# A change to a kernel

A Trainium2 kernel in raw Bass. Each change is traced through the code before it is run; then its result is given, and at the end why.

## The inputs

From the reference program:

~~~python
D_MODEL = 1024
BATCH = 1
SEQ = 1024
DEPTH = 1
CTX_LEN = 256
GRID_W = 64
CHUNK = 128
RET_HEADS = 4
RET_QK_DIM = 128
RET_V_DIM = 128
RET_WIDTH = RET_HEADS * RET_V_DIM
GMLP_GROUPS = 4
GMLP_GROUP_DIM = 128
GMLP_WIDTH = GMLP_GROUPS * GMLP_GROUP_DIM
MIX_WIDTH = RET_WIDTH + GMLP_WIDTH
IN_COLS = 4 * RET_WIDTH + 2 * GMLP_WIDTH
D_FF = 2816
N_MOD = 9
ROPE_BASE = 10000.0
EPS = 1e-6
kernel_name = "hybrid_retention_gmlp_macaron_dit"
_drawn_inputs = setup_inputs
def setup_inputs(seed: int = 0) -> dict:
    key = jax.random.key(seed)
    ks = jax.random.split(key, 20)
    f32 = jnp.float32
    nrm = lambda k, s, sc: jax.random.normal(k, s, f32) * sc
    base_rate = np.log(-np.log(1.0 - 2.0 ** (-5.0 - np.arange(RET_HEADS)))).astype(np.float32)
    ret_decay = jnp.asarray(base_rate)[None, None, :] + nrm(ks[12], (DEPTH, 2, RET_HEADS), 0.05)
    return {
        "x": nrm(ks[0], (BATCH, SEQ, D_MODEL), 1.0),
        "c": nrm(ks[1], (BATCH, D_MODEL), 1.0),
        "ctx": nrm(ks[2], (BATCH, CTX_LEN, D_MODEL), 1.0),
        "c_ctx": nrm(ks[3], (D_MODEL,), 1.0),
        "w_ada": nrm(ks[4], (DEPTH, D_MODEL, N_MOD * D_MODEL), 0.02),
        "b_ada": nrm(ks[5], (DEPTH, N_MOD * D_MODEL), 0.02),
        "norm_g": 1.0 + nrm(ks[6], (DEPTH, 3, D_MODEL), 0.02),
        "ffn1_w1": nrm(ks[7], (DEPTH, D_MODEL, 2 * D_FF), D_MODEL ** -0.5),
        "ffn1_w2": nrm(ks[8], (DEPTH, D_FF, D_MODEL), D_FF ** -0.5),
        "w_in": nrm(ks[9], (DEPTH, D_MODEL, IN_COLS), D_MODEL ** -0.5),
        "ret_decay": ret_decay,
        "gmlp_ws": nrm(ks[10], (DEPTH, GMLP_GROUPS, CHUNK, CHUNK), 0.5 * CHUNK ** -0.5),
        "gmlp_bs": 1.0 + nrm(ks[11], (DEPTH, GMLP_GROUPS, CHUNK), 0.02),
        "w_out": nrm(ks[13], (DEPTH, MIX_WIDTH, D_MODEL), MIX_WIDTH ** -0.5),
        "ffn2_w1": nrm(ks[14], (DEPTH, D_MODEL, 2 * D_FF), D_MODEL ** -0.5),
        "ffn2_w2": nrm(ks[15], (DEPTH, D_FF, D_MODEL), D_FF ** -0.5),
        "final_g": 1.0 + nrm(ks[16], (D_MODEL,), 0.02),
    }
def setup_inputs(seed=0):
    import zlib
    import numpy as np
    out = dict(_drawn_inputs(seed))
    spreads = {}
    factors = {}
    for name, (base, spread) in spreads.items():
        noise = np.random.default_rng([zlib.crc32(name.encode()), seed]).standard_normal(out[name].shape)
        drawn = base * np.exp(spread * noise) if base else spread * noise
        out[name] = __import__('jax').numpy.asarray(drawn.astype(out[name].dtype))
    for name, factor in factors.items():
        out[name] = (out[name] * factor).astype(out[name].dtype)
    return out
~~~

## The kernel

This version passes the check below. Parts that the changes do not touch are left out, as marked.

~~~python
from collections import namedtuple
from contextlib import ExitStack
import numpy as np
import concourse.bass as bass
from concourse import mybir
ALU = mybir.AluOpType
ACT = mybir.ActivationFunctionType
F32 = mybir.dt.float32
F32R = mybir.dt.float32r
P = 128
D = 1024
KT = D // P
SEQ, CTX = 1024, 256
# ... lines 14 to 19 left out
TB = 512
# ... lines 21 to 38 left out
BLOCKS = [(1, 0, CTX), (0, 0, TB), (0, TB, TB)]
# ... lines 40 to 42 left out
ADA_DVE = (3,)
ADA_PE = tuple(n for n in range(8) if n not in ADA_DVE)
ADA_SPLIT = (6, 7)
ADA_CTX = 20
ADA_PAIR = 14
ADA_SUMS = (5, 6, 5, 5) + (6, 5, 5, 5) * 3
ADA_FIRST_ADDS = {1: 1, 4: 2, 7: 3, 9: 4, 12: 5}
NRING = 6
ADA_PERIODS = {14 + i: ADA_CTX + i for i in range(8)}
ADA_STEPS = tuple(range(ADA_CTX + 8, N_ADA))
NM = 7
A0, B_, A1, D_ = 0, 1, 7, 6
HALF = NF // 2
STEPS = NM * HALF
NSLOT = 6
CTX_OPERANDS = 2 * NF
MAJOR = 4
SUMS = 4 * HALF
ORDER = (0, 1, 2, 3, 4, 6, 5)
Y_BANKS, Z_BANKS = (2, 3, 4, 5), (0, 1, 6, 7)
COLUMN_STEPS = ((26, 8, ADA_STEPS[:2]), (70, 24, ADA_STEPS[2:5]))
EVICT = ((0, 1), (0, 1), (0, 0), (1, 0), (1, 0), (0, 0), (1, 1))
DIRECT = (2, 3, 4, 5)
SLOT1 = (0, 1, 4, 2, 3, 5, 6)
ORDER1 = (0, 1, 6, 2, 3, 4, 5)
def mixer_fills():
    fills, late = [], []
    for i, (kind, a, p) in enumerate(MIX_UNITS):
        if kind == "ctx":
            fills.append((i, a, p, 0))
        elif kind == "out":
            fills += [(i, "out", a, 2 * p + t) for t in range(2)]
        elif a in ("v", "vg"):
            fills += [(i, a, p, j) for j in range(4)]
            if a == "v":
                if p == 0:
                    fills += [(i, "state0", d, 0) for d in range(2)]
                h = 2 * p
                head = lambda h, *names: [(i, name, h, j) for name in names for j in range(2)]
                fills += head(h, "kt", "score", "uf", "ub", "o") + head(h + 1, "kt", "score")
                fills += [(i, "ysum", h, 0)] + head(h + 1, "uf", "ub") + head(h, "yscale") + head(h + 1, "o")
                late = [[(i + 1, "ysum", h + 1, 0)], [(i + 1, "yscale", h + 1, j) for j in range(2)]]
        else:
            for n in range(4):
                t, tb = (n % 2, n // 2) if (a, p) in (("k", 0), ("u", 1)) else (n // 2, n % 2)
                fills.append((i, a, 2 * p + t, tb))
                if a == "u":
                    fills.append((i, "mixed", 2 * p + t, tb))
                if late:
                    fills += late.pop(0)
    return fills
FILLS = mixer_fills()
FILL = {(name, a, b): n for n, (_, name, a, b) in enumerate(FILLS)}
LAST_FILL = [max(n for n, f in enumerate(FILLS) if f[0] == i and f[1] in (a, kind)) for i, (kind, a, _) in enumerate(MIX_UNITS)]
FIRST_FILL = [min(n for n, f in enumerate(FILLS) if f[0] == i) for i in range(len(MIX_UNITS))]
SCALED = {p: [(1, 2 * (p - 11) + k) for k in range(2)] for p in range(11, 15)}
SCALED.update({p: [(2, 4 * (p - 16) + k) for k in range(4)] for p in (16, 17)})
TOKENS = {15: [(1, k) for k in range(4)], 16: [(1, k) for k in range(4, 8)], 17: [(2, k) for k in range(4)],
          18: [(2, k) for k in range(4, 8)]}
Block = namedtuple("Block", ("wraw wsum wh wl m p1 u2 u3 c11 c12 c22 g2 g1 fp fyd"))
def ada_sums_done(p):
    return sum(ADA_SUMS[:max(0, p + 1)])
def ada_units_done(p):
    return 8 + 2 * (ada_sums_done(p) // ADA_PAIR)
def sums_place(j):
    return ((j + 1) // 2 % 2, (j + 1) % 2) if j else (0, 0)
def sums_count(a):
    return min(a, ADA_CTX - 1) - 8 + len(ADA_DVE) + 1 + 2 * max(0, a - ADA_CTX + 1)
def latent_load_count(a):
    return 16 * (3 + (a - ADA_CTX) // 2 + 1)
def layer(nc, x, ctx, c2, ada_units, w_units, w2_units, b_ada, norm_g, final_g, decay, ws, bs, cosine, sine, consts, powers, ident, out):
    stack = ExitStack()
    spill = nc.dram_tensor("ctx_stream", (P, KT, CTX), F32, kind="Internal").ap()
    def scratch(name, n, width):
        return [nc.dram_tensor(f"{name}{f}", (n, P, width), F32, kind="Internal").ap() for f in range(2)]
    gated_dram = scratch("gated", NF, SEQ)
    first_sum_dram = scratch("first_gated_sum", HALF, TB)
    gated_sum_dram = scratch("gated_sums", HALF, 3 * TB)
    weight_sum_dram = scratch("down_weight_sums", HALF, 4 * TB)
    with stack:
        def at(name, shape, dt, offset):
            return nc.alloc_sbuf_tensor_at(name, shape, dt, offset=offset)
        R = 256
        top = [R + 78080]
        def keep(name, shape, dt):
            n = 4 * int(np.prod(shape[1:]))
            n += -n % 32
            top[0] += n
            return at(name, shape, dt, top[0] - n)
        HIGHS = top[0]
        HH = keep("HH", [P, KT, SEQ], F32R)
        LOWS = top[0]
        HL = keep("HL", [P, KT, SEQ], F32R)
        W = top[0]
        WR = keep("WR", [P, 2, KT, UC], F32)
        WH = keep("WH", [P, 2, KT, UC], F32R)
        WL = keep("WL", [P, 2, KT, UC], F32R)
        MODS = keep("MODS", [P, NMOD * KT, 2], F32)
        BA = keep("BA", [P, NMOD * KT, 2], F32)
        GAIN = keep("GAIN", [P, 3, KT, 2], F32)
        GATE = keep("GATE", [P, 3, KT, 2], F32)
        NG = keep("NG", [P, 3, KT], F32)
        FG = keep("FG", [P, KT], F32)
        ID = keep("ID", [P, P], F32)
        ONES = keep("ONES", [P, P], F32)
        CIN = keep("CIN", [P, KT, 2], F32)
        CS = keep("CS", [P, KT, 2], F32)
        MS = keep("MS", [P, 32], F32)
        RS = keep("RS", [P, 32], F32)
        NEGH = keep("NEGH", [P, 32], F32)
        LG = keep("LG", [P, 8], F32)
        IDX = keep("IDX", [P, Z_END], F32)
        Z = keep("Z", [P, 8, Z_END], F32)
        X = keep("X", [P, KT, SEQ], F32)
        XC = at("XC", [P, KT, CTX], F32, R - 64)
        HCH = at("HCH", [P, KT, CTX], F32R, R + 8192 - 64)
        HCL = at("HCL", [P, KT, CTX], F32R, R + 16384 - 64)
        AWP = [at(f"AWP{j}", [P, 2, KT, UC], F32, (HIGHS, LOWS)[j // 2] + 16384 * (j % 2)) for j in range(4)]
        AW = [AWP[j // 2][:, j % 2] for j in range(8)]
        AS = at("AS", [P, 2, 2, 2, UC], F32, R + 24576)
        ROWS = at("ROWS", [4, 2, UC], F32, R + 42496)
        AWL = {n: at(f"AWL{n}", [P, KT, UC], F32R, LOWS + 8192 * (n % 4)) for n in ADA_SPLIT}
# ... lines 165 to 174 stand in the diff
        PR = at("PR", [P, 2, CTX], F32, R + 73920)
        PRL = at("PRL", [P, 2, CTX], F32R, R + 73920)
# ... lines 177 to 185 stand in the diff
            for b in (1, 2):
                NB[place, b] = (SQ_LATER, LATER)
        HF = {0: [at(f"HF0_{n}", [P, CTX], F32, R + 16384 + 1024 * n) for n in range(KT)],
              1: [at(f"HF1_{n}", [P, TB], F32, R + 69632 + 2048 * n) for n in range(4)]}
        KF = at("KF", [P, 2, SEQ], F32, R)
        QF = at("QF", [P, 2, SEQ], F32, R + 8192)
        V = at("V", [P, NCH, UC], F32, R + 16384)
        KZ = [at(f"KZ{d}", [P, NCH, P], F32, R + 24576 + 4096 * d) for d in range(2)]
        PM = at("PM", [P, NCH, P], F32, R + 32768)
        XI = at("XI", [P, 8, P], F32, R + 36864)
        RET = at("RET", [P, HEADS, SEQ], F32, R + 40960)
        KC = at("KC", [P, 2, 2, HEADS, P], F32, R + 40960)
        VC = at("VC", [P, 2, HEADS * P], F32, R + 49152)
        CST = at("CST", [P, C_END], F32, R + 53248)
        DT = at("DT", [P, 2, P], F32, R + 55872)
        COS = at("COS", [P, SEQ], F32, R + 57344)
        SIN = at("SIN", [P, SEQ], F32, R + 61440)
        V2 = at("V2", [P, NCH, UC], F32, R + 57344)
        DM = at("DM", [P, HEADS, P], F32, R + 65536)
        TMP = at("TMP", [P, 2, TB], F32, R + 69632)
        S0 = at("S0", [P, 2, HEADS, P], F32, R + 73728)
        GM = at("GM", [P, GROUPS, SEQ], F32, R)
        MIXD = at("MIXD", [P, 2, TB], F32, R + 24576)
        GU = at("GU", [P, 2, TB], F32, R + 28672)
        WST = at("WST", [P, GROUPS, P], F32, R + 32768)
        BB = at("BB", [P, GROUPS, P], F32, R + 34816)
        BST = at("BST", [P, 16, 6], F32, R + 67584)
        MV = at("MV", [P, 16, 2], F32, R + 67584 + 384)
        ST = at("ST", [P, 3, 4, P], F32, W + 8192)
        SG1 = at("SG1", [P, TB], F32, W + 14336)
        HB = [at(f"HB{q}", [P, SEQ], F32, W + o) for q, o in enumerate((16384, 24576))]
        U2 = at("U2", [P, TB], F32, W + 20480)
        U5 = at("U5", [P, TB], F32, W + 22528)
        WB = at("WB", [P, 5, TB], F32, W + 28672)
        TBF = at("TBF", [P, 3, TB], F32, W + 38912)
        AWB = at("AWB", [P, KT, UC], F32, W + 28672)
        ASB = at("ASB", [P, 2, UC], F32, W + 36864)
        WVH = at("WVH", [P, NM, 4, P], F32R, R + 49152)
        WVL = at("WVL", [P, NM, 4, P], F32R, R + 63488)
        B11, B12 = at("B11", [P, 4, TB], F32, R), at("B12", [P, 4, TB], F32, R + 8192)
        B21, B22 = at("B21", [P, 4, TB], F32, R + 16384), at("B22", [P, 4, TB], F32, R + 40960)
        V2H, V2L = at("V2H", [P, 4, TB], F32R, R + 24576), at("V2L", [P, 4, TB], F32R, R + 40960)
        V3H, V3L = at("V3H", [P, 4, TB], F32R, R), at("V3L", [P, 4, TB], F32R, R + 8192)
        V4H, V4L = at("V4H", [P, 4, TB], F32R, R + 32768), at("V4L", [P, 4, TB], F32R, R + 16384)
        RAW1 = at("RAW1", [P, KT, UC], F32, R + 32768)
        HHF, HLF = at("HHF", [P, KT, SEQ], F32, HIGHS), at("HLF", [P, KT, SEQ], F32, LOWS)
        SLOTS = []
        for j, o in enumerate((24576, 40960, 49152)):
            SLOTS.append((at(f"DRAW{j}", [P, 2, TB], F32, R + o)[:, :, :], at(f"DLOW{j}", [P, 2, TB], F32R, R + o)[:, :, :],
                          at(f"DHIGH{j}", [P, 2, TB], F32R, R + o + 4096)[:, :, :]))
        for k in (0, 2, 4):
            SLOTS.append((HLF[:, k:k + 2, TB:SEQ], HL[:, k:k + 2, TB:SEQ], HH[:, k:k + 2, TB:SEQ]))
        SQT = [HHF, HLF]
        OUT = [at(f"OUT{b}", [P, KT, TB], F32, o) for b, o in enumerate((R, R + 40960))]
        PS = [stack.enter_context(nc.psum_tensor(f"PS{b}", [P, 512], F32)) for b in range(8)]
        ST_BANK, RB_BANK = PS[6], PS[7]
        sem = lambda name: stack.enter_context(nc.semaphore(name))
        s_c = sem("c_loaded")
        s_const = sem("const_loaded")
        s_cst = sem("decay_consts_loaded")
        s_rope = sem("rope_loaded")
        s_gw = sem("gmlp_weights_loaded")
        s_x = [sem(f"x_loaded{b}") for b in range(3)]
        s_first = [sem(f"ada_loaded{j}") for j in range(8)]
        s_adv = sem("ada_sums_ready")
        s_raw = [sem(f"unit_loaded{s}") for s in range(2)]
        s_hi = sem("unit_high_done")
        s_half = sem("first_unit_low_half_done")
        s_lo = [sem(f"unit_low_done{s}") for s in range(2)]
        s_w2raw = [sem(f"ctx_down_unit_loaded{s}") for s in range(2)]
        s_cs = sem("silu_c_ready")
        s_ada = sem("ada_product_ready")
        s_awh = sem("ada_high_done")
        s_awl = sem("ada_low_done")
        s_rows = sem("ada_rows_copied")
        s_asum = sem("ada_sum_chain")
        s_as0 = sem("ada_first_product_done")
        s_col = sem("ada_columns_ready")
        s_mods = sem("mods_done")
        s_coef = sem("coefficients_ready")
# ... lines 266 to 271 left out
        s_rb = sem("norm_scale_ready")
        s_xm = sem("scaled_done")
# ... lines 274 to 349 left out
        J = {key: j for j, key in enumerate(NORMS)}
# ... lines 351 to 421 left out
        def streams(b):
            return (XCB, HCHB, HCLB) if b == 0 else (X, HH, HL)
        block = stack.enter_context(nc.Block())
        @block.sync
        def _(sp):
# ... lines 427 to 479 left out
            def feed_forward(f, at_step):
# ... lines 481 to 520 left out
                def load_step(s):
# ... lines 522 to 532 left out
                    for a, src in enumerate(step_sources(f, s)):
# ... lines 534 to 615 left out
        def _(pool):
# ... lines 617 to 640 left out
            def feed_forward(f):
# ... lines 642 to 679 left out
                if f:
                    for n, slot in enumerate(DIRECT):
# ... lines 682 to 741 left out
            for n, (i, name, a, b) in enumerate(FILLS):
# ... lines 743 to 779 left out
        def _(act):
# ... lines 781 to 832 left out
            def ctx_product_high(p):
                act.wait_ge(s_prod, p + 1)
                act.activation(PRH[:, p % 2, :], PR[:, p % 2, :], ACT.Copy).then_inc(s_rh, 1)
            high(0, 16)
            first_adds(0)
            for p in range(NF):
# ... lines 839 to 841 left out
                act.activation(PR[:, p % 2, :], PS[p % 2][:, 0:CTX], ACT.Silu).then_inc(s_silu, 1)
# ... lines 843 to 1063 left out
            for n, (i, name, a, b) in enumerate(FILLS):
# ... lines 1065 to 1110 left out
                if (name, a, b) == ("out", 1, 4):
                    act.wait_ge(BS[1].wraw, 16)
                    for n, slot in enumerate(DIRECT):
# ... lines 1114 to 1135 left out
        def _(dve):
# ... lines 1137 to 1141 left out
            link(dve.memset(ONES[:, :], 1.0))
# ... lines 1143 to 1321 left out
            def ctx_down_low(p):
# ... lines 1323 to 1326 left out
                dve.tensor_tensor(PRL[:, p % 2, :], PR[:, p % 2, :], PRH[:, p % 2, :].bitcast(F32),
                                  ALU.subtract).then_inc(s_rl, 1)
            for p in range(NF):
# ... lines 1330 to 1373 left out
                dve.tensor_tensor(PR[:, p % 2, :], PR[:, p % 2, :], PS[p % 2][:, CTX:2 * CTX], ALU.mult).then_inc(s_prod, 1)
            ctx_down_low(NF - 1)
            def feed_forward(f, at_step):
# ... lines 1377 to 1501 left out
                else:
                    dve.wait_ge(s_yb, NF)
                    dve.wait_ge(s_x[0], 32)
                    for k in range(KT):
                        xv, c = XCB[:, k, :], k % 2 * CTX
                        dve.scalar_tensor_tensor(xv, PS[2 + k // 2][:, c:c + CTX], GATE[:, 0, k, 1:2], xv,
# ... lines 1508 to 1545 left out
            def mixer_opening(s):
# ... lines 1547 to 1559 left out
                if s == 34:
                    dve.wait_ge(s_rb, J[1, 0] + 1)
                    for k in range(KT):
                        dve.tensor_tensor(XC[:, k, :], XC[:, k, :], scale_bank(1, 0)[:, 0:CTX], ALU.mult).then_inc(s_xm, 1)
# ... lines 1564 to 1643 left out
            for n, (i, name, a, b) in enumerate(FILLS):
# ... lines 1645 to 1762 left out
        def _(pe):
# ... lines 1764 to 1767 left out
            def norm_sum(place, b):
# ... lines 1769 to 1772 left out
                for c in range(n // P):
                    ins = pe.matmul(ST_BANK[:, c:c + 1], acc[:, c * P:(c + 1) * P], ONES[:, 0:1], start=True, stop=True)
                ins.then_inc(s_st, 1)
            def norm_scale(place, b):
# ... lines 1777 to 1779 left out
                earlier = [i for i, key in enumerate(NORMS[:j]) if scale_bank(*key) is bank]
# ... lines 1781 to 1793 left out
            def ctx_columns(n, j):
                pe.wait_ge(s_adv, j + 1)
                r, u = sums_place(j)
                for c in range(4):
                    t, v = c // 2, c % 2
                    ins = pe.matmul(PS[6][:, 16 + 4 * (n % 4) + c:17 + 4 * (n % 4) + c],
                                    AS[:, r, v, u, t * P:(t + 1) * P], ONES[:, 0:1], start=True, stop=True)
                ins.then_inc(s_col, 1)
            def latent_columns(a):
                _, acc, bank = latent_places(a)
                pe.wait_ge(s_adv, sums_count(a))
                for t in range(2):
                    c = 16 + 2 * (a % 8) + t
                    ins = pe.matmul(bank[:, c:c + 1], acc[:, t * P:(t + 1) * P], ONES[:, 0:1], start=True, stop=True)
# ... lines 1808 to 1850 left out
            def ctx_gate_up(p):
# ... lines 1852 to 1858 left out
                for half in range(2):
                    cols = slice(half * P, (half + 1) * P)
                    for k in range(KT):
# ... lines 1862 to 1865 left out
                        ins = mm3(bank[:, half * CTX:(half + 1) * CTX], WH[:, slot, k, cols], WL[:, slot, k, cols],
                                  HCHB[:, k, :], HCLB[:, k, :], k == 0, k == KT - 1)
                ins.then_inc(s_gu, 1)
            def ctx_down(p):
                pe.wait_ge(s_rl, 2 * p + 2)
                for d in range(KT):
                    dst = PS[2 + d // 2][:, d % 2 * CTX:(d % 2 + 1) * CTX]
                    wh, wl = (t[p % 2][:, d * P:(d + 1) * P] for t in (W2H, W2L))
                    pe.matmul(dst, wh, PRH[:, p % 2, :], start=p == 0 and d % 2 == 0, stop=False, skip_group_check=True)
                    pe.matmul(dst, wh, PRL[:, p % 2, :], start=False, stop=False, skip_group_check=True)
                    ins = pe.matmul(dst, wl, PRH[:, p % 2, :], start=False, stop=p == NF - 1, skip_group_check=True)
# ... lines 1877 to 1893 left out
            def square_sum(t, k, ready, first=False):
                pe.wait_ge(*ready)
                for c in range(4):
                    ins = pe.matmul(ST_BANK[:, c:c + 1], SQT[t][:, k, c * P:(c + 1) * P], ONES[:, 0:1],
# ... lines 1898 to 2060 left out
            for n, (i, name, a, b) in enumerate(FILLS):
# ... lines 2062 to 2147 left out
                elif name == "ysum":
                    for j in range(2):
                        pe.wait_ge(*release(FILL["o", a, j]))
                    for c in range(NCH):
                        ins = pe.matmul(ps[:, c:c + 1], KF[:, hh, c * P:(c + 1) * P], ONES[:, 0:1], start=True, stop=True)
# ... lines 2153 to 2193 left out
def _tables():
# ... lines 2195 to 2210 left out
    for n, v in enumerate((CHUNK - 1 - p, p, CTX - 1 - p, CTX - 1 - P - p, p, P + p, CHUNK + 0 * p)):
        powers[:, n] = v
    return (np.concatenate([cosine, cosine]), np.concatenate([sine, -sine]), c, powers, np.eye(P, dtype=np.float32))
def kernel(x, c, ctx, c_ctx, w_ada, b_ada, norm_g, ffn1_w1, ffn1_w2, w_in, ret_decay,
# ... lines 2215 to 2224 left out
    for i, (kind, part, p) in enumerate(MIX_UNITS):
# ... lines 2226 to 2252 left out
~~~

## The check

Each version is built for the chip and then run in the instruction-level simulator with its race detector on. The run must end, and the outputs must be finite and agree with the reference within bounds. A version can fail by a data race, a semaphore race, a deadlock, NaN or inf, wrong values, a read of memory that it has not written, or a refusal by the build. The simulator fills memory that was never written with NaN and refuses most reads of bytes that still belong to an earlier tile. The race detector takes semaphore waits and drains, with what follows from them, as order. Queue order serves between TensorE's matmuls and transposes, except in the row-tile case below; on another engine it does not order a compute instruction's write after an earlier compute instruction's read, whatever the distance. It also counts as data races, when nothing orders them, two engines on one PSUM bank and 32-partition quadrant, reads included; two matmuls from different row tiles of one tiling mode into one bank and quadrant; and two Pool instructions in which different Q7 cores both read or both write the same 16 partitions, the cores being counted from each operand's start partition. A wait on an engine's compute instruction covers its earlier compute instructions. Most reads of SBUF or PSUM bytes last written under another tensor's name are refused, padding included.

## Change 1, to the kernel above

~~~diff
--- before.py
+++ after.py
@@ -165,10 +165,10 @@
         CSS = at("CSS", [P, KT, 4], F32R, R + 41472)
         SEL = at("SEL", [4, 2], F32, R + 41728)
         XCB = at("XCB", [P, KT, CTX], F32, R + 32768)
-        HCHB = at("HCHB", [P, KT, CTX], F32R, R + 49152 + 64)
-        HCLB = at("HCLB", [P, KT, CTX], F32R, R + 57344 + 64)
+        HCHB = at("HCHB", [P, KT, CTX], F32R, R + 49152 - 64)
+        HCLB = at("HCLB", [P, KT, CTX], F32R, R + 57344 - 64)
         W2R, W2L, W2H = [], [], []
-        for j, o in enumerate((32768, 65664)):
+        for j, o in enumerate((32768, 65536)):
             W2R.append(at(f"W2R{j}", [P, D], F32, R + o))
             W2L.append(at(f"W2L{j}", [P, D], F32R, R + o))
             W2H.append(at(f"W2H{j}", [P, D], F32R, R + o + 4096))
@@ -177,9 +177,9 @@
         PRH = at("PRH", [P, 2, CTX], F32R, R + 75968)
         def squares(name, ring, n, offset):
             return at(name, [P, ring, n], F32, R + offset)
-        FIRST = at("ACC0", [P, TB], F32, R + 12288)
+        FIRST = at("ACC0", [P, TB], F32, R + 45056)
         MIXER, LATER = at("ACC1", [P, TB], F32, R + 65536), at("ACC2", [P, TB], F32, R + 28672)
-        SQ_X, SQ_MIX, SQ_LATER = squares("SQX", 4, TB, 40960), squares("SQ1", 4, TB, 57344), squares("SQ2", 2, TB, 24576)
+        SQ_X, SQ_MIX, SQ_LATER = squares("SQX", 4, TB, 8192), squares("SQ1", 4, TB, 57344), squares("SQ2", 2, TB, 24576)
         NB = {(0, 0): (squares("SQ0", 2, TB, 8192), FIRST), (0, 1): (SQ_X, FIRST), (0, 2): (SQ_X, FIRST),
               (1, 0): (squares("SQ10", KT, CTX, 57344), MIXER), (1, 1): (SQ_MIX, MIXER), (1, 2): (SQ_MIX, MIXER)}
         for place in (2, 3):
~~~

### Trace

1. The hunks, in order.
 - `HCHB` moves from R+49216 to R+49088, and `HCLB` from R+57408 to R+57280.
 - `W2R1`/`W2L1` move from R+65664 to R+65536; `W2H1` follows at R+69632.
 - `FIRST` (ACC0) moves from R+12288 to R+45056.
 - `SQ_X` moves from R+40960 to R+8192.
 - No shape, semaphore, PSUM bank or loop changes.

2. Sizes in bytes. `HCHB` is 8·256·4 = 8192, so it covers [49088, 57280). `HCLB` covers [57280, 65472). W2 slot 1 covers [65536, 73728). `PR` starts at 73920. Each pair is disjoint, with 64 bytes between `HCLB` and `W2R1` as before. The starts are multiples of 4, which satisfies the alignment rule for fp32. This chain closes by arithmetic.

3. Could `HF1` now meet W2 slot 1 differently? `HF1_0` is [69632, 71680) and `HF1_1` ends at 73728. Both met the old `W2H1` at [69760, 73856), except for 128 bytes at each end. `HF1` is the place-1 latent staging, while W2 serves the ctx pairs. `ctx_down_low(NF - 1)` precedes the latent feed_forward, so no new phase meets here.

4. `FIRST` is 2048 bytes: [45056, 47104). Neighbours alive in the opening are `CSS` [41472, 41600), `SEL` at 41728, and `ROWS` [42496, 44544). `XCB` ends at 40960 and `HCHB` starts at 49088. All are clear of it. The old SQX covered `ROWS`, so this side is looser than before.

5. `SQ_X` is 4·2048 = 8192 bytes: [8192, 16384). `SQ0` is [8192, 12288), so slots 0 and 1 now reuse its bytes. Can a square of (0,1) land while an add of (0,0) still reads `SQ0`? The scale of (0,0) follows `norm_sum`, whose matmul reads the finished accumulator. The ctx operands, and so pair 0, depend on that scale. If the block-1 squares are issued after that point, the order holds through it. Their exact place is in left-out lines. `HF0` starts at 16384 and `XC` ends at 8128, so both are clear.

6. `HCH` [8128, 16320) overlaps the new SQX, but it belongs to the mixer. `mixer_opening` scales `XC` only at s == 34 of the latent steps, long after the first-place norms.

7. Which tensors end at R+49152? `B22` and `V2L` at [40960, 49152), `DHIGH1` at [45056, 49152), and `KC` at [40960, 49152). `RET` crosses that address. The old HCHB began at 49216, above every tensor ending there. The new one shares [49088, 49152) with each. That is `HCHB[:, 0, 0:16]` against the last 16 floats of `B22[:, 3, :]`. Can one of them be written while `HCHB` is live?

8. Lifetime of `HCHB`: `ctx_gate_up(p)` runs `mm3(..., HCHB[:, k, :], HCLB[:, k, :], ...)` for every pair, with k from 0. D_FF/128 = 22 pairs, so k = 0 is read at p = 0, at p = 11 and finally at p = 21.

9. Work inside those pairs: `SCALED` gives p = 11..14 to block 1, and p = 16, 17 to block 2. `TOKENS` gives p = 15, 16 to block 1 (k 0..7), p = 17 to `(2, 0..3)` and p = 18 to `(2, 4..7)`. These are 16 tiles of 512 tokens, exactly the 4·4 tiles of B11, B12, B21 and B22. By name, B22 is the upper four k of block 2, hence p = 18.

10. Is the destination really B? The writing line is left out. The layout supports it. During the ctx pairs the spans that `AS`, W2 slot 0 and `HCHB` (but for its first 64 bytes) leave are [0, 24576) and [40960, 49152), `SQ_X` and `FIRST` apart. B11, B12, B21 and B22 fill exactly those spans. `HF1` cannot serve, since it sits on W2 slot 1 and PR. `HHF` remains possible, so this stays an inference.

11. Under it, the token write of (2, 7) at p = 18 covers `HCHB[:, 0, 0:16]`, while TensorE still reads those columns at p = 19, 20 and 21. A wait for an earlier gate-up cannot cover those later reads, and no later write restores `HCHB`. The write and a gate-up read in flight are unordered. Any ordered later read would find bytes under B22's name.

12. Does the moved SQX meet B in the same way? Block-2 squares precede its scaling at p = 16. B12, on the same bytes, receives block 2 at p = 17, behind the norm scale. B11 and B21 avoid [8192, 16384). `FIRST` inside B22 is read before that scale too. Both close.

13. Weighing: the moved squares and accumulator appear sound. The 64-byte overlap of `HCHB` with `B22` is the likely fault, first met as an unordered write against the gate-up matmul reads around p = 18. A refusal for another tensor's bytes is the second form. The uncertainty is the unseen destination of `TOKENS`. The forecast is a data race.

Verdict before the run: it fails with a data race (chance of passing: 36 in 100).

### Result

The version failed with a data race.

~~~text
RaceCondition: Single-core race (core 0)
WRITE(B22_156) without proper synchronization with prior op READ(HCHB_85) which is PE instruction #1361, but this WRITE is only synchronized with PE instructions through #1358.
Prior Instruction I-10700 :  PE Matmult out=[dt.float32@PS1_set:[[512, 128], [1, 256]]] in=[dt.float32r@HCHB_85_set:[[2048, 128], [1, 256]], dt.float32r@WL_53_set:[[4096, 128], [1, 128]]] start_tensor_calc=False stop_tensor_calc=False tile_size=(128, 128) tile_position=(0, 0) 
Current Instruction I-5815 : DVE TensorTensor wait:S[norm_scale_ready]>=3 out=[dt.float32@B22_156_set+1536:[[2048, 128], [1, 512]]] in=[dt.float32@X_70_set+7680:[[8192, 128], [1, 512]], dt.float32@PS7_set:[[512, 128], [1, 512]]] op=AluOpType.mult  update:S[scaled_done]++1
~~~

## Trying a fix

Step 11 found this: the DVE write of `B22_156` at +1536 meets `HCHB_85`, read by PE #1361 where order reaches #1358. With `W2R1` left where it is, a repair can start `HCHB` at B22's end, R+49152, and move `HCLB` to R+57344, clear of it and ending at `W2R1`.

~~~diff
--- before.py
+++ after.py
@@ -166,6 +166,6 @@
         SEL = at("SEL", [4, 2], F32, R + 41728)
         XCB = at("XCB", [P, KT, CTX], F32, R + 32768)
-        HCHB = at("HCHB", [P, KT, CTX], F32R, R + 49152 - 64)
-        HCLB = at("HCLB", [P, KT, CTX], F32R, R + 57344 - 64)
+        HCHB = at("HCHB", [P, KT, CTX], F32R, R + 49152)
+        HCLB = at("HCLB", [P, KT, CTX], F32R, R + 57344)
         W2R, W2L, W2H = [], [], []
         for j, o in enumerate((32768, 65536)):
~~~

`B22` ends at 49152, where `HCHB` now begins; `HCHB` ends at 57344 and `HCLB` at 65536, exactly where `W2R1` begins. The spans touch but share no byte, so the reported pair disappears. `W2H1` still ends below `PR`. The moved `SQ_X` and `FIRST` stay; a later use of bytes near the new edges, in left-out lines, is the remaining risk. It looks small, since those spans met the same tensors before. Chance of passing: 90 in 100.

The patched version passed the check.

The run confirms that the overlap was the fault and that `SQ_X`, `FIRST` and `W2R1` may stay where the change put them; the patched version was not run on a chip. The patch cures and adds no order. It gives up 64 bytes of the shift and the gap between `HCLB` and `W2R1`. The two moved lines were tested only together. Step 11 has the overlap right, but the write reported is the scaling multiply, not its "token write".

## Why change 1 failed

The rule comes from the check: a DVE write must be ordered after the PE reads of the same bytes. No such order was needed before the change, because `HCHB` began at R+49216, 64 bytes above B22's end. A chip would be harmed too (not run): the bytes overlap, and `ctx_gate_up` reads k = 0 for every later pair, so those would multiply wrong values.

The trace in hindsight. The forecast was right, by the real cause. Steps 7, 8 and 11 decided it: 64 shared bytes, k = 0 read by every pair, and an unordered write. Step 11's "The token write of (2, 7) at p = 18" is not the write reported. The message shows `X` times `PS7` incrementing `scaled_done`, the scaling multiply. In `SCALED`, (2, 7) is 4·(17−16)+3, so p = 17. Step 9's "hence p = 18" and step 12's "at p = 17" for B12 rest on the same mix-up: `SCALED` gives (2, 0..3) to p = 16. Step 10 was a stated inference on left-out lines; the message shows `B22` as the destination of the scaling multiply, and does not show what `TOKENS` writes. Steps 3, 5 and 12 leaned on unseen order. The patched version keeps `W2R1`, `SQ_X` and `FIRST` as the change moved them and passed, which bears out their conclusions.

To carry over. When a buffer at a hand-set offset is moved by a few bytes, recompute its first and last byte against every tensor that ends, starts or crosses there, including those written in other phases while it is still read. Then count the last read, as here with `HCHB` at k = 0.
